# A change to a kernel

A Trainium2 kernel in raw Bass. Each change is traced through the code before it is run; then its result is given, and at the end why.

## The inputs

From the reference program:

~~~python
D_MODEL = 2048
BATCH = 1
SEQ = 512
DEPTH = 1
HG_HEADS = 8
HG_HEAD_DIM = 128
HG_WIDTH = HG_HEADS * HG_HEAD_DIM
ML_HEADS = 4
ML_QK_DIM = 128
ML_V_DIM = 256
ML_QK_WIDTH = ML_HEADS * ML_QK_DIM
ML_V_WIDTH = ML_HEADS * ML_V_DIM
ML_CONV = 4
CHUNK = 64
D_FF = 5632
FFN_CONV = 3
EPS = 1e-6
SPLIT_SIZES = (HG_WIDTH, HG_WIDTH, HG_WIDTH, HG_WIDTH, 2 * ML_QK_WIDTH, ML_V_WIDTH, ML_V_WIDTH, ML_HEADS, ML_HEADS, D_MODEL, D_MODEL)
IN_WIDTH = sum(SPLIT_SIZES)
FG_OFFSET = sum(SPLIT_SIZES[:8])
kernel_name = "hybrid_hgrn2_mlstm_convffn_block"
_drawn_inputs = setup_inputs
def setup_inputs(seed: int = 0) -> dict:
    key = jax.random.key(seed)
    ks = jax.random.split(key, 24)
    f32 = jnp.float32
    def nrm(k, shape, scale):
        return jax.random.normal(k, shape, f32) * scale
    def gains(k, shape):
        return 1.0 + nrm(k, shape, 0.05)
    b_in = nrm(ks[6], (DEPTH, IN_WIDTH), 0.02)
    b_in = b_in.at[:, FG_OFFSET:FG_OFFSET + ML_HEADS].add(jnp.linspace(3.0, 6.0, ML_HEADS, dtype=f32))
    return {
        "x": nrm(ks[0], (BATCH, SEQ, D_MODEL), 1.0),
        "norm_mix_pre": gains(ks[1], (DEPTH, D_MODEL)),
        "norm_mix_post": gains(ks[2], (DEPTH, D_MODEL)),
        "norm_ffn_pre": gains(ks[3], (DEPTH, D_MODEL)),
        "norm_ffn_post": gains(ks[4], (DEPTH, D_MODEL)),
        "w_in": nrm(ks[5], (DEPTH, D_MODEL, IN_WIDTH), D_MODEL ** -0.5),
        "b_in": b_in,
        "hg_lb_logits": nrm(ks[7], (DEPTH + 1, HG_WIDTH), 0.1),
        "hg_norm": gains(ks[8], (DEPTH, HG_WIDTH)),
        "ml_conv_w": nrm(ks[9], (DEPTH, ML_CONV, 2 * ML_QK_WIDTH), ML_CONV ** -0.5),
        "ml_conv_b": nrm(ks[10], (DEPTH, 2 * ML_QK_WIDTH), 0.02),
        "ml_norm": gains(ks[11], (DEPTH, ML_V_WIDTH)),
        "w_up_a": nrm(ks[12], (DEPTH, HG_WIDTH, D_MODEL), HG_WIDTH ** -0.5),
        "w_up_b": nrm(ks[13], (DEPTH, ML_V_WIDTH, D_MODEL), ML_V_WIDTH ** -0.5),
        "w_out": nrm(ks[14], (DEPTH, D_MODEL, D_MODEL), D_MODEL ** -0.5),
        "ffn_w_gate": nrm(ks[15], (DEPTH, D_MODEL, D_FF), D_MODEL ** -0.5),
        "ffn_w_up": nrm(ks[16], (DEPTH, D_MODEL, D_FF), D_MODEL ** -0.5),
        "ffn_conv_w": nrm(ks[17], (DEPTH, FFN_CONV, D_FF), FFN_CONV ** -0.5),
        "ffn_conv_b": nrm(ks[18], (DEPTH, D_FF), 0.02),
        "ffn_w_down": nrm(ks[19], (DEPTH, D_FF, D_MODEL), D_FF ** -0.5),
    }
def setup_inputs(seed=0):
    import zlib
    import numpy as np
    out = dict(_drawn_inputs(seed))
    spreads = {}
    factors = {'hg_lb_logits': 6.629, 'ml_conv_b': 6.63, 'ffn_conv_b': 4.901}
    for name, (base, spread) in spreads.items():
        noise = np.random.default_rng([zlib.crc32(name.encode()), seed]).standard_normal(out[name].shape)
        drawn = base * np.exp(spread * noise) if base else spread * noise
        out[name] = __import__('jax').numpy.asarray(drawn.astype(out[name].dtype))
    for name, factor in factors.items():
        out[name] = (out[name] * factor).astype(out[name].dtype)
    return out
~~~

## The kernel

This version passes the check below. Parts that the changes do not touch are left out, as marked.

~~~python
from contextlib import ExitStack
import concourse.bass as bass
from concourse import mybir
ALU = mybir.AluOpType
ACT = mybir.ActivationFunctionType
AX = mybir.AxisListType
F32 = mybir.dt.float32
F32R = mybir.dt.float32r
ds = bass.ds
P = 128
D = 2048
T = 512
# ... lines 13 to 19 left out
FG = 4
# ... lines 21 to 59 left out
FF_STEPS = FT // FG
LAST = FF_STEPS - 1
PAIRS = 4
HALF = KT // 2
# ... lines 64 to 66 left out
D1, D2, D3, D4, D5, D6, D7 = range(11, 18)
DOWN = 10
# ... lines 69 to 72 left out
HALF_TIME = [(2, G1), (2, G5), (2, G6), (2, G2), (2, G7), (2, G3), (0, D7), (2, G4), (1, D7),
             (3, G1), (3, G5), (3, G6), (3, G2), (3, G7), (3, G3), (0, D1), (3, G4), (1, D1)]
FIRST = OPENING + [(1, q) for q in (G6, G7, G3, G4)] + HALF_TIME
BOTH = [(0, G1), (0, G5), (0, G6), (0, G3), (0, D5), (0, G7), (0, D6), (0, G2), (1, D5), (0, G4), (1, D6), (0, D3),
        (1, G1), (1, D3), (1, G2), (0, D4), (1, G5), (1, G6), (0, D2), (1, G7), (1, G3), (1, D4), (1, G4), (1, D2)]
MIDDLE = BOTH + HALF_TIME
# ... lines 79 to 81 left out
DOWNS = [op for op in MIDDLE if op[1] > DOWN]
DOWN_X = len([op for op in BOTH if op[1] > DOWN])
# ... lines 84 to 96 left out
            ((3, A22),), ((0, B21Y), (0, B22X), (1, B11X)), ((0, B22Y), (2, A21), (0, B11X)), ((1, B11Y), (0, B12X)),
            ((2, A11), (3, A12)), ((1, B12Y),), ((0, B11Y), (1, B22Y), (1, B21Y), (3, A21)), ((0, B12Y), (1, A12), (1, B22X)))
LANDINGS_FIRST = (((2, A22),), ((0, A11), (1, A21), (1, B12X)), ((1, A11), (2, A12)), ((0, A12), (1, A22), (3, A11)),
                  ((0, A22), (3, A22)), ((0, B22X), (1, B11X)), ((2, A21), (0, B11X)), ((0, B12X),),
                  ((2, A11), (3, A12)), ((0, A21),), ((3, A21),), ((1, A12), (1, B22X)))
CELL_AFTER = {(0, S1): (-1, 3, G2), (0, S2): (-1, 3, G4), (0, S4): (-1, 1, D1), (0, LO1): (-1, 3, G6),
              (0, V2): (0, 0, G5), (0, LO6): (0, 0, G3), (1, V2): (0, 0, G6),
              (1, LO1): (0, 1, D5), (1, LO2): (0, 0, D3), (1, S1): (0, 0, G4), (1, S2): (0, 1, D6), (1, S4): (0, 1, G1),
              (2, S1): (0, 1, D4), (2, S2): (0, 1, G4), (2, S4): (0, 1, G3),
              (3, LO1): (0, 0, D7), (3, S2): (0, 2, G3), (3, S4): (0, 1, D7)}
CELL_AFTER_FIRST = {(1, S1): (0, 0, G3), (1, S2): (0, 0, G2), (1, S4): (0, 0, G7), (2, S1): (0, 0, G4)}
CELL_AFTER_FINAL = {(3, LO1): (0, 0, D2), (3, S1): (0, 1, G6), (3, S4): (0, 2, G1)}
SUMS = ((0, S1), (0, S3), (0, S2), (0, S4), (0, V1), (0, V2), (1, V1), (1, V2), (0, V4), (1, S1), (1, S2), (1, S4), (1, S3), (1, V4),
        (2, S1), (2, S2), (2, S4), (2, S3), (0, V3), (1, V3), (3, S1), (3, S2), (3, S4), (3, S3))
SUMS_FIRST = ((0, S1), (0, S2), (0, S4), (0, S3), (1, S1), (1, S2), (1, S4), (1, S3),
              (2, S1), (2, S3), (2, S2), (2, S4)) + SUMS[18:]
SUMS_AT = {0: ((0, S4),), 1: ((0, V1),), 2: ((0, V2),), 5: ((1, V1),), 6: ((1, V2),), 12: ((0, V4),),
           13: ((1, S1),), 14: ((1, S2),), 15: ((1, S4),), 16: ((1, S3),), 18: ((1, V4),), 22: ((2, S1),), 23: ((2, S2),),
           24: ((2, S4),), 25: ((2, S3),), 26: ((0, V3),), 29: ((1, V3),), 31: ((3, S1),), 32: ((3, S2),), 33: ((3, S4),),
           34: ((3, S3),), 37: ((4, S1),), 40: ((4, S3),), 41: ((4, S2),)}
SUMS_AT_FIRST = {12: ((2, S1),), 13: ((2, S3), (2, S2)), 14: ((2, S4),)}
SUMS_AT_FINAL = {29: ((3, S1),), 30: ((3, S2),), 31: ((3, S4),), 32: ((3, S3),)}
ACT_ORDER = (D5, D6, D3, D4, D2, D7, D1)
ACT_SUMS = (S1, S2, S4, S3)
ACT_SUM_AT = {0: S1, 1: S2, 3: S4, 27: S3}
# ... lines 122 to 130 stand in the diff
OPENING_BANKS = (4, 6, 5, 7, 6, 6, 4, 4, 4)
HALVES = ((0, 1), (2, 3))
OUT_HALVES = ((2, (0, 1), 0), (3, (0, 1), 2), (2, (2, 3), 4), (3, (2, 3), 2))
OUT_AT = {(block, n): 8 + 2 * k + s for k, (block, tiles, _) in enumerate(OUT_HALVES) for s, n in enumerate(tiles)}
OUT_BANK = {(block, n): bank + s for block, tiles, bank in OUT_HALVES for s, n in enumerate(tiles)}
PB = 0
PB_GATES = 56
PLB = 88
PHG = 104
PML = 112
PCB = 120
PCW = 128
PFB = 160
PFW0 = 204
PFW1 = 256
def build(nc, x, norm_mix_pre, norm_mix_post, norm_ffn_pre, norm_ffn_post, w_in, b_in, hg_lb_logits, hg_norm,
          ml_conv_w, ml_conv_b, ml_norm, w_up_a, w_up_b, w_out, ffn_w_gate, ffn_w_up, ffn_conv_w, ffn_conv_b,
          ffn_w_down, out):
    x_d = x.rearrange("b t d -> (b t) d")
    out_d = out.rearrange("b t d -> (b t) d")
    def ktiles(w):
        return w.rearrange("l (j p) n -> p (l j) n", p=P)
    w_in_d, w_out_d, w_gate_d, w_up_d, w_down_d = map(ktiles, (w_in, w_out, ffn_w_gate, ffn_w_up, ffn_w_down))
    up_a_d, up_b_d = ktiles(w_up_a), ktiles(w_up_b)
    def row_on_all(v, a, n):
        return v[0:1, a:a + n].broadcast_to([P, n])
    gates_d = nc.dram_tensor("merge_gates", (2, KT, P, T), F32).ap()
# ... lines 158 to 164 stand in the diff
        def sem(name):
            return ctx.enter_context(nc.semaphore(name))
        small = sb("small", [P, 264])
        m_prev = sb("m_prev", [ML_H, TT + 1])
        ident = sb("ident", [P, P])
        here = nc.sbuf_base
        sb("to_line", [P, (-here % LINE) // 4])
        assert nc.sbuf_base % LINE == 0
        with ExitStack() as over:
            h_both = over.enter_context(nc.sbuf_tensor("h", [P, 2, KT, T], F32R))
            h_hi, h_lo = h_both[:, 0, :, :], h_both[:, 1, :, :]
        with ExitStack() as over:
            hl_flat = over.enter_context(nc.sbuf_tensor("hl", [P, 2 * KT * T], F32R))
        h_rows = sb("h_rows", [P, 2 * KT * T])
        with ExitStack() as over:
            raw = over.enter_context(nc.sbuf_tensor("raw", [P, RING, U], F32))
            w_hi, w_lo = (over.enter_context(nc.sbuf_tensor(n, [P, RING, U], F32R)) for n in ("w_hi", "w_lo"))
        with ExitStack() as over:
            cells = over.enter_context(nc.sbuf_tensor("cells", [P, 12, HALF * P], F32))
        with ExitStack() as over:
            cell_parts = over.enter_context(nc.sbuf_tensor("cell_parts", [P, 12, HALF * P], F32R))
        quads = sb("quads", [P, 6, HALF * P])
        with ExitStack() as over:
            op_ring = over.enter_context(nc.sbuf_tensor("op_ring", [P, 3, 2, HALF * P], F32R))
        sum_ring = sb("sum_ring", [P, 3, 2, HALF * P])
# ... lines 190 to 276 left out
        D2_ = D // 2
        LEFT, RIGHT = slice(0, D2_), slice(D2_, D)
        rows_t3 = ar(32, 2 * D2_).rearrange("p (n d) -> p n d", n=2)
        Q = HALF * P
        op_hi, op_lo = ([op_ring[:, s, part, :] for s in range(3)] + [op_3[:, part * Q:(part + 1) * Q]] for part in range(2))
        op_sum = [sum_ring[:, s, 1, :] for s in range(3)] + [ar(68, Q)]
        SUM1, SUM2 = quads[:, 5, :], quads[:, 4, :]
        places = [cells[:, s, :] for s in range(12)] + [ar(60 + 4 * s, Q) for s in range(3)]
        places_parts = [cell_parts[:, s, :] for s in range(12)] + [more_parts[:, s * Q:(s + 1) * Q] for s in range(3)]
        cell_rows, cell_lo = ([t[s] for s in PLACES] for t in (places, places_parts))
        hi_cells = [places_parts[s] for s in HI_PLACES]
        early_rows, early_lo = ({q: t[:, 12288 + Q * k:12288 + Q * (k + 1)] for k, q in enumerate((G1, G2))} for t in (h_rows, hl_flat))
        tail_raw, tail_lo, tail_hi = ([t[:, q * Q:(q + 1) * Q] for t in ts for q in range(4)] for ts in (
            (h_rows[:, 0:4096], ar(16, 4096)), (hl_flat[:, 0:4096], h_t2), (h_t1, hl_flat[:, 4096:8192])))
        act_rows = ar(48, 6 * T).rearrange("p (r n t) -> p r n t", r=6, n=2)
        act_lo = act_rows_parts[:, :].rearrange("p (r n t) -> p r n t", r=6, n=2)
        act_hi = act_parts[:, :].rearrange("p (s n t) -> p s n t", s=2, n=2)
        AR11, AR21, AR12, AR22, AR5, AR6 = range(6)
        ACT_ROW = {D5: AR21, D6: AR5, D3: AR6, D4: AR22, D2: AR12, D7: AR5, D1: AR6}
        ACT_HI = {D5: 0, D6: 1, D3: 0, D4: 1, D2: 0, D7: 1, D1: 0}
        a0 = 72 * KB
        ff_pad = arena[:, a0:a0 + 2 * (T + 2)].rearrange("p (s t) -> p s t", s=2)
        a0 += 2 * (T + 2)
        ff_x = arena[:, a0:a0 + 3 * T].rearrange("p (s t) -> p s t", s=3)
        X1, X2, X3 = range(3)
        a0 += 3 * T
# ... lines 303 to 313 stand in the diff
        x1_last = cells[:, 2:4, :].rearrange("p s d -> p (s d)")
        z_gain = cells[:, 8:10, :].rearrange("p s d -> p (s d)")
        z_junk = stage[:, 0, :]
        z_last = [cell_rows[(1, 2)[d // 2]][:, 512 * (d % 2):512 * (d % 2) + 512] for d in range(4)]
        lb = small[:, 0:8]
        omlb = small[:, 8:16]
        lb_t = small[:, 16:40]
        gbias = small[:, 72:73]
        cols = small[:, 128:176].rearrange("p (n k c) -> p n k c", n=TT, k=3)
        ss = small[:, 176:192]
        ms = small[:, 192:200]
        rstd = small[:, 200:208]
        neg_half = small[:, 208:216]
        dec = small[:, 216:232].rearrange("p (h c) -> p h c", c=2)
        den = small[:, 232:240]
        ones_col = small[:, 240:242]
        decm = small[:, 250:254]
        ss2 = small[:, 260:264]
        ps = ctx.enter_context(nc.psum_tensor("ps", [P, 8, 512], F32))
        def bank2(b, h):
            return ps[:, b:b + 2, :].rearrange("p b c -> p (b c)").rearrange("p (h c) -> p h c", h=h)
        hT_, hA_, hO_ = bank2(0, HG_H), bank2(2, HG_H), bank2(4, HG_H)
        mX = [ps[:, h, 0:ML_AUG] for h in range(ML_H)]
        HALF_V = ML_D // 2
        mN = [[(ps[:, 4 + h, 0:ML_AUG], slice(0, ML_AUG))] for h in range(2)]
        mN += [[(ps[:, 6, HALF_V * h:HALF_V * (h + 1)], slice(0, HALF_V)),
# ... lines 340 to 383 left out
        read_back = [sem(f"read_back{s}") for s in range(4)]
# ... lines 385 to 392 left out
        y_gate_loaded, y_hi, y_lo = sem("y_gate_loaded"), sem("y_hi"), sem("y_lo")
        qk_conv_done, qk_ready = sem("qk_conv_done"), sem("qk_ready")
        rows_exp, cols_turned, rows_ready = (sem(n) for n in ("rows_exp", "cols_turned", "rows_ready"))
        ml_keys_ready, ml_scores_done, ml_exponents, ml_weights_ready, ml_weights_masked, ml_scores_ready, ml_queries_ready, ml_weighted_keys = (sem(n) for n in ("ml_keys_ready", "ml_scores_done", "ml_exponents", "ml_weights_ready", "ml_weights_masked", "ml_scores_ready", "ml_queries_ready", "ml_weighted_keys"))
        ml_out_done, ml_new_state = (sem(n) for n in ("ml_out_done", "ml_new_state"))
        ml_h_low, ml_h_ready, ml_squares, ml_ms_ready, ml_rstd_ready, ml_normed, ml_out_turned, ml_out_kept = (sem(n) for n in ("ml_h_low", "ml_h_ready", "ml_squares", "ml_ms_ready", "ml_rstd_ready", "ml_normed", "ml_out_turned", "ml_out_kept"))
        mg_used = sem("mg_used")
        up_evac = sem("up_evac")
        m_ready, m_hi, m_lo = sem("m_ready"), sem("m_hi"), sem("m_lo")
        o_tok_done = sem("o_tok_done")
        o_evac = sem("o_evac")
        o_sq = sem("o_sq")
        x2_loaded = sem("x2_loaded")
        wg_loaded, wg_split, mem_zero, decay_kept, hg_sums = (sem(n) for n in ("wg_loaded", "wg_split", "mem_zero", "decay_kept", "hg_sums"))
        mix_ms_ready, mix_rstd_ready, x1_ready = (sem(n) for n in ("mix_ms_ready", "mix_rstd_ready", "x1_ready"))
        g_post_loaded = sem("g_post_loaded")
        turned2, th_rest = sem("turned2"), sem("th_rest")
        neg_ready = sem("neg_ready")
        cell_landed = quad_landed + raw_loaded + [tile_stored[2], x_loaded[0], tile_stored[3], x_loaded[1]]
        loads_before = [IN_PAIRS] * 4 + [0] * 2 + [(U_OUT + NU_OUT) // RING] * 2 + [tiles_stored(2) // 16 + 1, TT // 2] * 2
        ff_tap, ff_chain, ff_conv, ff_gelu, ff_mul = (sem(n) for n in ("ff_tap", "ff_chain", "ff_conv", "ff_gelu", "ff_mul"))
        act_summed, act_hi_ready, act_lo_ready = sem("act_summed"), sem("act_hi_ready"), sem("act_lo_ready")
        dn_evac, tail_done, down_evac = sem("dn_evac"), sem("tail_done"), sem("down_evac")
        acc_added = [sem(f"acc_added{n}") for n in range(STAGES)]
        acc_joined = sem("acc_joined")
# ... lines 418 to 423 stand in the diff
                engine.wait_ge(signal, count)
        def opening(i, p):
            return isinstance(i, int) and (i, p) == (0, 0)
        def early(i, x, q):
            return isinstance(i, int) and (i, x) == (0, 1) and q in (G1, G2)
        def ops_before(i):
            return IN_OPS if isinstance(i, int) and i == 0 else IN_OPS + OPS * i - LATE
        def sequence(i):
            if isinstance(i, int):
                return FIRST if i == 0 else FINAL if i == LAST else MIDDLE
            return MIDDLE
        def at_op(i, pos):
            n = len(sequence(i))
            return (i, pos) if pos < n else (i + 1, pos - n)
        def done(i, x, q):
            return ops_before(i) + sequence(i).index((x, q)) + 1
        def pair_before(i, p):
            return (i, p - 1) if p else (i - 1, 3)
        def hi_slot(i, pos):
            return (pos + 1) % 3 if isinstance(i, int) and i == 0 else pos % 3
        def later_by(i):
            return LATE if isinstance(i, int) and i == 0 else 0
        def cell_of(i, key):
            if isinstance(i, int) and i == 0 and key in CELLS_OPENING:
                return CELLS_OPENING[key]
            return CELLS_FINAL[key] if isinstance(i, int) and i == LAST and key in CELLS_FINAL else CELLS[key]
# ... lines 450 to 455 left out
        def summed(i, key):
            if isinstance(i, int) and i in (0, LAST):
# ... lines 458 to 460 left out
        def cell_free(engine, i, key):
# ... lines 462 to 465 left out
            after = CELL_AFTER_FIRST if ints and i == 0 else CELL_AFTER_FINAL if ints and i == LAST else {}
# ... lines 467 to 476 left out
            return IN_PARTS + 3 * (PAIRS * i + p) + order.index(q) + 1
        def folded(i, p, q):
            order = FOLD_OPENING if opening(i, p) else FOLD_ORDER[p]
            return IN_FOLDS + 4 * (PAIRS * i + p) + order.index(q) + 1
        def tile_ends(i, p):
            return G2 if p == 0 and not opening(i, p) else G3
        def bank_of(p, q):
            return {G5: 6, G3: 6, G2: 7}.get(q, 4 + p % 2)
        def source_of(x, q):
            return (x, {G1: A11, G2: A12, G4: A22, G5: S1, G6: S2, G3: S4, G7: A21,
                        D5: B12Y, D6: V2, D3: B22Y, D4: V2, D2: B21Y, D7: B22X, D1: B11X}[q])
        def sum_of(x, q):
            return (x, {G5: S1, G6: S2, G3: S4, G7: S3, D5: V1, D6: V2, D4: V4, D7: V3}[q])
        def lo_of(i, x, q):
            if q == G1 and not early(i, x, q):
                return (x, LO1)
            if q == G2 and (x == 1 and not early(i, x, q) or opening(i, x)):
                return (x, LO2)
            return (x, LO6) if q == D6 else None
        def down_index(i, b, q):
            return len(DOWNS) * i - DOWN_X + DOWNS.index((b, q))
        def act_index(i, q):
            return 7 * i - 5 + ACT_ORDER.index(q) + 1
        def act_sum_index(i, s):
            return 4 * i - 3 + ACT_SUMS.index(s) + 1
# ... lines 502 to 508 stand in the diff
        LAST_COLS = ((0, 1), (1, 3), (3, 4))
        TILE_BANKS = ((0, 2, 6, 4), (1, 3, 7, 5))
        @block.sync
        def _(sp):
            def load(u, s, src):
                sp.wait_ge(lo_ready, u + 1)
                j, n = src.shape[1], src.shape[2]
                sp.dma_start(raw[:, s, :].rearrange("p (j n) -> p j n", j=j), src).then_inc(raw_loaded[s], 16)
                assert j * n == U
            def columns(first, units, w, c0, width=P):
                with sp.Fori(0, units // 2) as i:
                    for s in range(2):
                        load(first + 2 * i + s, s, w[:, :, ds(c0 + width * (2 * i + s), width)])
            def blocks(first, n, w, c0):
                with sp.Fori(0, n) as i:
                    for q in range(4):
                        load(first + 4 * i + q, q % 2, w[:, 4 * q:4 * q + 4, ds(c0 + 512 * i, 512)])
            def load_x(t):
                sp.wait_ge(xn_ready, t + 1)
                sp.dma_start(n_x[:, t % 2, :], x_d[t * P:(t + 1) * P, :]).then_inc(x_loaded[t % 2], 16)
            def load_i(i, q):
                load(U_I + 4 * i + q, q % 2, w_in_d[:, 4 * q:4 * q + 4, C_I + 512 * i:C_I + 512 * i + 512])
            sp.dma_start(gain_rows[0:P:32, :], norm_mix_pre.rearrange("l (r c) -> (l r) c", r=4)).then_inc(gain_loaded, 16)
            sp.dma_start(n_x[:, 0, 0:D // 2], x_d[0:P, 0:D // 2]).then_inc(x_first, 16)
            sp.dma_start(n_x[:, 0, D // 2:D], x_d[0:P, D // 2:D]).then_inc(x_loaded[0], 16)
# ... lines 534 to 542 left out
            def load_in_quads(r):
                g, pair = group_of(r)
                c = GROUP_COLUMNS[g] + 2 * P * pair
                for part, n, k, sums, lo in ((A22, 1, 1, 1, P4), (A11, 0, 0, 3, P1), (A21, 1, 0, 3, None), (A12, 0, 1, 4, P2)):
# ... lines 547 to 552 left out
                    src = w_in_d[:, HALF * k:HALF * (k + 1), c + P * n:c + P * n + P]
                    sp.dma_start(quads[:, part, :].rearrange("p (j n) -> p j n", j=HALF), src).then_inc(quad_landed[part], 16)
# ... lines 555 to 567 left out
            sp.dma_start(f_all, proj_d[W_F, :, :, :].rearrange("m p t -> p m t")).then_inc(read_back[0], 16)
# ... lines 569 to 571 left out
            sp.dma_start(q_all, proj_d[W_Q, :, :, :].rearrange("m p t -> p m t")).then_inc(read_back[1], 16)
# ... lines 573 to 575 left out
            sp.dma_start(v_hg, v_d.rearrange("n p c -> p n c")).then_inc(read_back[2], 16)
# ... lines 577 to 588 left out
            def load_quad(i, p, part):
                w = w_gate_d if p % 2 == 0 else w_up_d
                n, k = {A22: (1, 1), A21: (1, 0), A11: (0, 0), A12: (0, 1)}[part]
                src = w[:, HALF * k:HALF * (k + 1), (FG * i + 2 * (p // 2) + n) * P:(FG * i + 2 * (p // 2) + n + 1) * P]
                sem_, count = landed(i, (p, part))
                sp.dma_start(cell_rows[cell_of(i, (p, part))].rearrange("p (j n) -> p j n", j=HALF), src).then_inc(sem_, 16)
            def load_down(i, b, part):
# ... lines 596 to 598 left out
                src = w_down_d[:, f:f + 2, c:c + 512]
                sem_, count = landed(i, (b, part))
                sp.dma_start(cell_rows[CELLS[b, part]].rearrange("p (j n) -> p j n", j=2), src).then_inc(sem_, 16)
# ... lines 602 to 619 left out
            for k, q in enumerate((G1, G2)):
                sp.dma_start(early_rows[q].rearrange("p (j n) -> p j n", j=HALF), w_up_d[:, HALF * k:HALF * (k + 1), 0:P])\
                    .then_inc(read_back[3], 16)
            store_x1(3)
            def step_loads(i):
                later, last = i > 0, i == LAST
                if later:
# ... lines 627 to 632 left out
                    after_op(i, 0, D5)
# ... lines 634 to 636 left out
                    after_op(i, 0, D6)
# ... lines 638 to 640 left out
                    after_op(i, 1, D3)
# ... lines 642 to 657 left out
                if later:
                    after_op(i, 0, D4)
# ... lines 660 to 666 left out
                if not last:
                    after_op(i, 1, G6)
                    load_down(i, 0, B12X)
                    if later:
                        after_op(i, 0, D2)
# ... lines 672 to 677 left out
                if later:
                    after_op(i, 1, D2)
# ... lines 680 to 691 left out
                after_op(i, 2, G2)
                load_quad(i + 1, 0, A11)
                after_op(i, 2, G7)
                load_down(i, 0, B11X)
                after_sum(i, 1, V3)
                load_quad(i + 1, 0, A21)
                after_op(i, 2, G4)
                load_quad(i + 1, 0, A22)
                after_op(i, 3, G1)
                load_down(i, 1, B11X)
                after_sum(i, 3, S3)
                load_quad(i + 1, 0, A12)
                after_op(i, 3, G5)
                load_down(i + 1, 1, B11Y)
                after_op(i, 3, G7)
                load_down(i + 1, 0, B11Y)
                after_op(i, 3, G3)
                load_down(i + 1, 0, B12Y)
                after_op(i, 0, D1)
                load_down(i + 1, 0, B22Y)
            for i in range(FF_STEPS):
                step_loads(i)
            def gone(p, q):
                sp.wait_ge(op_done, done(LAST, p, q))
            def fetch_tail(group, d):
# ... lines 717 to 746 stand in the diff
            for k, (a, b) in enumerate(LAST_COLS):
                sp.wait_ge(fin_done_dve, b)
                sp.dma_start(out_d[3 * P:, 512 * a:512 * b], acc[3][:, 512 * a:512 * b]).then_inc(out_stored, 16)
            sp.wait_ge(out_stored, 16 * 3)
            for n in range(STAGES):
                sp.wait_ge(acc_added[n], all_added(n) + 16)
        @block.tensor
        def _(pe):
            pe.sem_inc(unit_done, RING)
            pe.sem_inc(turned, 8)
            for credit in (hg_scores_done, hg_out_done, ml_scores_done):
                pe.sem_inc(credit, 1)
            def split_ready(u, part):
                if part == 0:
                    pe.wait_ge(hi_ready, u + 1)
                else:
                    pe.wait_ge(lo_ready, u + 1 + RING)
            def cm_unit(u, n, s, b0=6, k_hi=h_hi, k_lo=h_lo):
                pe.wait_ge(cm_evac, n + 1)
                w = [t[:, s, :].rearrange("p (j n) -> p j n", j=KT) for t in (w_hi, w_lo)]
                split_ready(u, 0)
                for k in (k_hi, k_lo):
                    for j in range(KT):
                        pe.matmul(ps[:, b0 + s, :], w[0][:, j, :], k[:, j, :], start=(k is k_hi and j == 0), stop=False)
                split_ready(u, 1)
# ... lines 772 to 939 left out
            for i in range(TT):
# ... lines 941 to 956 left out
                if i == 0:
                    pe.wait_ge(read_back[2], 16)
# ... lines 959 to 1068 left out
            def turn_pieces(r):
# ... lines 1070 to 1076 left out
                if q in (G1, G2):
                    pe.wait_ge(xn_ready, 2 + TT + n + 1)
                    rows = x_rows[:, n, LEFT if q == G1 else RIGHT]
                elif q == G5:
                    pe.wait_ge(xn_left, 2 + n + 1)
                    rows = x_rows[:, 2 + n, LEFT]
                elif q == G3:
                    pe.wait_ge(xn_ready, 2 + TT + 2 + n + 1)
                    rows = x_rows[:, 2 + n, RIGHT]
                elif q == G6:
                    pe.wait_ge(h_summed, T_OPS + 2 + 2 * n)
                    rows = x_rows[:, n, LEFT]
# ... lines 1089 to 1091 left out
                else:
                    pe.wait_ge(h_summed, T_OPS + 5 + n)
                    rows = x_rows[:, n, RIGHT]
# ... lines 1095 to 1134 left out
            def times_h(i, x, q, pos, bank, between=None, middle=None):
                o = ops_before(i) + pos
                src, apart = source_of(x, q), lo_of(i, x, q)
                part_hi = hi_cells[hi_slot(i, pos)].rearrange("p (j n) -> p j n", j=HALF)
                part_lo = early_lo[q] if early(i, x, q) else cell_lo[cell_of(i, src if apart is None else apart)]
# ... lines 1140 to 1185 left out
            def down(i, b, q, pos):
                o, m = ops_before(i) + pos, down_index(i, b, q)
                bank = 2 * (DOWNS.index((b, q)) % 2)
# ... lines 1189 to 1194 left out
                past(pe, dn_evac, 2 * (m - 1))
# ... lines 1196 to 1250 left out
            with pe.Fori(1, LAST) as i:
                ff_step(i)
            ff_step(LAST)
# ... lines 1254 to 1267 left out
            TAIL_OPS = ops_before(LAST) + len(FINAL)
            pe.wait_ge(dn_evac, 2 * len(DOWNS) * LAST)
            pe.wait_ge(act_lo_ready, ACT_END + 1)
            for d in range(4):
# ... lines 1272 to 1274 left out
                elif d == 3:
                    pe.wait_ge(halves_added, folded(LAST, 3, G4))
# ... lines 1277 to 1291 left out
        def _(act):
# ... lines 1293 to 1379 left out
            def tile_steps(g, m):
                steps = (2, 1, 2, 1, 2, 1)
                return 8 * sum(steps[:g]) + steps[g] * m
# ... lines 1383 to 1453 left out
            act.wait_ge(read_back[0], 16)
# ... lines 1455 to 1600 left out
            def hi(i, pos):
# ... lines 1602 to 1608 left out
                if early(i, x, q):
                    act.wait_ge(read_back[3], 32)
                elif q in (G1, G2, G4, D1, D2, D3):
# ... lines 1612 to 1625 left out
                cols = slice(TH, T) if q == G4 else slice(0, T)
                act.copy(to[:, cols], ps[:, bank, cols]).then_inc(product_copied, 1)
            def first_tap(i, p, n):
                t = FG * i + 2 * (p // 2) + n
                act.wait_ge(halves_added, folded(i, p, G4 if n else tile_ends(i, p)))
                if isinstance(i, int) and i == 0:
                    act.wait_ge(turned2, len(TURNS))
                else:
                    act.wait_ge(op_done, done(i, 1, D5 if p == 0 else D2))
                act.activation(act_rows[:, p:p + 2, n, :], ff_pad[:, n, 2:2 + T].rearrange("p (h t) -> p h t", h=2), ACT.Identity,
                               scale=prm[:, ds(PFW1 + FT + t, 1)], bias=prm[:, ds(PFB + t, 1)]).then_inc(ff_tap, 1)
            def gelu(i, p, n):
                act.wait_ge(ff_conv, FG * i + 2 * (p // 2) + n + 1)
                act.activation(act_rows[:, p:p + 2, n, :], act_rows[:, p:p + 2, n, :], ACT.Gelu_apprx_tanh).then_inc(ff_gelu, 1)
            def rows_hi(i, q):
                if q in (D5, D6, D3, D7):
                    act.wait_ge(act_summed, act_sum_index(i, {D5: S1, D6: S2, D3: S4, D7: S3}[q]))
                else:
                    act.wait_ge(ff_mul, FG * i + (2 if q == D1 else 0))
                if q in (D5, D6):
                    act.wait_ge(op_done, done(i - 1, 1, D1 if q == D5 else D7))
                elif q in (D3, D4, D2) or not (isinstance(i, int) and i == 0):
                    act.wait_ge(op_done, done(i, 1, {D3: D5, D4: D6, D2: D3, D7: D4, D1: D2}[q]))
                source = {D7: AR5, D1: AR11}.get(q, ACT_ROW[q])
                act.copy(act_hi[:, ACT_HI[q], :, :], act_rows[:, source, :, :]).then_inc(act_hi_ready, 1)
            def down_copy(i, b, q):
# ... lines 1652 to 1659 stand in the diff
                if k + 2 < len(ops) or ops is not FINAL:
                    hi(i, k + 2)
                x, q = ops[k - 1] if k else (None, None)
                if q in (G1, G5, G6, G4) and not opening(i, x):
                    keep_product(i, x, q, bank_of(x, q))
                elif k and q > DOWN:
                    down_copy(i, x, q)
                if k > 1 and ops[k - 2] in ((0, tile_ends(i, 0)), (2, tile_ends(i, 2))):
                    first_tap(i, ops[k - 2][0], 0)
                elif k > 1 and ops[k - 2] in ((0, G4), (2, G4)) and not opening(i, ops[k - 2][0]):
                    first_tap(i, ops[k - 2][0], 1)
                if at_ in ACT_HI_AT and (ops is MIDDLE or at_ < len(BOTH)) or ops is FIRST and at_ in (28, 35):
                    rows_hi(i, ACT_HI_AT[at_])
                if k > 3 and ops[k - 4] in ((0, tile_ends(i, 0)), (2, tile_ends(i, 2))):
                    gelu(i, ops[k - 4][0], 0)
                elif k > 3 and ops[k - 4] in ((0, G4), (2, G4)):
                    gelu(i, ops[k - 4][0], 1)
            def tail_rows_hi(f):
                if f == 0:
                    act.wait_ge(ff_mul, FG * LAST + 2)
                    act.wait_ge(op_done, done(LAST, 1, D3))
                    act.copy(act_lo[:, AR5:AR6 + 1, :, :], act_rows[:, AR11:AR21 + 1, :, :]).then_inc(act_hi_ready, 1)
                else:
                    n = f - 2
                    act.wait_ge(ff_mul, FG * LAST + f + 1)
                    act.wait_ge(op_done, done(LAST, 1, D2))
                    act.copy(act_hi[:, :, n, :], act_rows[:, AR12:AR22 + 1, n, :]).then_inc(act_hi_ready, 1)
            def tail_part_hi(group, d):
                act.wait_ge(*tail_landed(group, d))
                act.wait_ge(op_done, done(LAST, 3, G2 if group else G5))
# ... lines 1690 to 1763 left out
            with act.Fori(1, LAST) as i:
                down_copy(i - 1, 1, D1)
                for k in range(OPS):
                    interval(i, k)
            down_copy(LAST - 1, 1, D1)
            for k in range(len(FINAL) + 1):
                interval(LAST, k)
# ... lines 1771 to 1781 left out
            def final_square(n, d):
# ... lines 1783 to 1787 left out
                act.activation(z_junk, acc[n][:, 512 * d:512 * d + 512], ACT.Square,
                               accum_out=ss[:, 4 * n + d:4 * n + d + 1]).then_inc(fin_squares, 1)
            def final_scale(n):
                act.wait_ge(fin_rstd_ready, n + 1)
                act.wait_ge(fin_gain_dve, (7, 8, 12)[n])
                act.activation(acc[n], acc[n], ACT.Copy, scale=rstd[:, n:n + 1]).then_inc(fin_scaled, 1)
# ... lines 1794 to 1804 left out
        def _(pool):
# ... lines 1806 to 1822 left out
            for t in range(TT):
# ... lines 1824 to 1826 left out
                if t in (1, 2):
                    for tile, r0, src in rows[:6] if t == 1 else rows[6:]:
                        pool.dma_start(prow[r0:r0 + src.shape[0], tile, :], src).then_inc(prm_loaded, 16)
# ... lines 1830 to 1881 left out
            with pool.Fori(0, 4) as i:
                for s in range(2):
                    pool.wait_ge(mg_used, 2 * i + s + 1)
                    for g in range(2):
                        pool.dma_start(m_gates[:, s, g, :, :], gates_d[g, ds(2 * (2 * i + s), 2), :, :]
                                       .rearrange("d p t -> p d t")).then_inc(tile_loaded[s], 16)
            pool.wait_ge(mg_used, 2 + 8)
            pool.wait_ge(m_lo, 1 + KT)
            pool.dma_start(g_post, row_on_all(norm_mix_post, 0, D)).then_inc(g_post_loaded, 16)
            for n in range(TT):
                pool.wait_ge(o_evac, 4 + 2 * n + 1)
                pool.dma_start(x_rows[:, n, :], x_d[n * P:(n + 1) * P, :]).then_inc(x2_loaded, 16)
            pool.dma_start(g_pre2, row_on_all(norm_ffn_pre, 0, D)).then_inc(x2_loaded, 16)
            def row_power(what, n):
                if what == "mix":
                    pool.wait_ge(mix_ms_ready, n + 1)
                    power(1, n).then_inc(mix_rstd_ready, 1)
                else:
                    pool.wait_ge(ms_ready, 1 + TT + n + 1)
                    power(1, 4 + n).then_inc(rstd_ready, 1)
            for what, n in (("mix", 0), ("mix", 1), ("x1", 0), ("x1", 1), ("mix", 2), ("mix", 3), ("x1", 2), ("x1", 3)):
                row_power(what, n)
            pool.wait_ge(o_evac, 4 + 16)
            pool.memset(ff_pad[:, :, 0:2], 0.0).then_inc(consts, 1)
            def add_product(i, b, q):
                m = DOWNS.index((b, q))
# ... lines 1908 to 1922 stand in the diff
                pool.dma_start(out_d[n * P:(n + 1) * P, :], acc[n], accum_op=ALU.add).then_inc(acc_added[n], 16)
            def final_power(n):
                pool.wait_ge(fin_ms_ready, n + 1)
                power(1, n).then_inc(fin_rstd_ready, 1)
            final_power(0)
            final_power(1)
            final_add(0)
            final_add(1)
            final_power(2)
            final_add(2)
            final_power(3)
        @block.vector
        def _(dve):
            for s_, n in ((lo_ready, RING), (xn_ready, 2), (h_lo_ready, 4), (tok_evac, 4), (ms_ready, 1), (hg_ms_ready, 1),
                          (y_lo, 1), (qk_conv_done, 1), (ml_ms_ready, 1), (ml_h_ready, 1), (mg_used, 2), (up_evac, 2), (halves_added, FOLDS),
                          ):
                dve.sem_inc(s_, n)
            def split_lo(u, rnd, s):
                dve.wait_ge(hi_ready, u + 1)
                dve.tensor_tensor(w_lo[:, s, :], raw[:, s, :], f32(w_hi[:, s, :]), ALU.subtract).then_inc(lo_ready, 1)
            made = [0]
            def then(ins):
                made[0] += 1
                ins.then_inc(dve_step, 1)
                dve.wait_ge(dve_step, made[0])
# ... lines 1948 to 1951 left out
            def row_scale(t, src, gain, to, a):
                dve.wait_ge(rstd_ready, t + 1)
                dve.scalar_tensor_tensor(out=to, in0=src, scalar=rstd[:, a:a + 1], in1=gain, op0=ALU.mult,
# ... lines 1955 to 2119 left out
            def in_fold_of(r, n, t, x, y):
                s = 2 * (r % 2) + n
                past(dve, tile_stored[s], 16 * (r // 2))
# ... lines 2123 to 2186 left out
            def hg_queries(i):
# ... lines 2188 to 2190 left out
                if i == 0:
                    dve.wait_ge(read_back[1], 16)
# ... lines 2193 to 2498 left out
            def rows_sum(i, s):
# ... lines 2500 to 2504 left out
                if s in (S2, S4):
                    dve.wait_ge(op_done, done(i - 1, 1, D7 if s == S2 else D1))
                elif s == S3 and not (isinstance(i, int) and i == 0):
                    dve.wait_ge(op_done, done(i, 1, D6))
                dve.tensor_tensor(act_rows[:, to, :, :], act_rows[:, a, :, :], act_rows[:, b, :, :],
                                  ALU.add if s == S1 else ALU.subtract).then_inc(act_summed, 1)
            def rows_lo(i, q):
                dve.wait_ge(act_hi_ready, act_index(i, q))
                if q == D1 and not (isinstance(i, int) and i == 0):
                    dve.wait_ge(op_done, done(i, 1, D3))
                source = AR11 if q == D1 else ACT_ROW[q]
# ... lines 2516 to 2571 left out
            def t3_rows(n):
                dve.wait_ge(xn_ready, 2 + TT + 4)
                dve.wait_ge(xn_left, 2 + 2)
                dve.tensor_tensor(rows_t3[:, n, :], x_rows[:, 2 + n, RIGHT], x_rows[:, 2 + n, LEFT], ALU.subtract).then_inc(h_summed, 1)
            def t2_rows(n):
                dve.wait_ge(h_summed, T_OPS + 1 + 2 * n)
                dve.wait_ge(turned2, 2)
                dve.tensor_tensor(x_rows[:, n, LEFT], rows_t3[:, n, :], x_rows[:, n, LEFT], ALU.add).then_inc(h_summed, 1)
            def t4_rows(n):
                dve.wait_ge(h_summed, T_OPS + 2 + 2 * n)
                dve.wait_ge(turned2, 4)
                dve.tensor_tensor(x_rows[:, n, RIGHT], x_rows[:, n, RIGHT], x_rows[:, n, LEFT], ALU.subtract).then_inc(h_summed, 1)
            weight_sum(0, (0, S1))
            weight_sum(0, (0, S2))
            x1_scale_half(2, LEFT, xn_left)
            x1_ms(3)
            lo(0, 2)
            x1_scale_half(3, LEFT, xn_left)
            x1_scale_half(2, RIGHT, xn_ready)
            weight_sum(0, (0, S4))
            x1_scale_half(3, RIGHT, xn_ready)
# ... lines 2593 to 2623 left out
            with dve.Fori(1, LAST) as i:
# ... lines 2625 to 2634 left out
            def tail_part_lo(group, d):
                s = 4 * group + d
                dve.wait_ge(op_hi_ready, ops_before(LAST) + len(FINAL) + s + 1)
# ... lines 2638 to 2640 left out
            def join_first(n):
                e, p5 = joined_parts[n]
                dve.wait_ge(read_back[n], 16 + 16 * 6)
                join(acc[n][:, RIGHT], e)
                dve.wait_ge(acc_joined, 2 * n + 1)
                join(acc[n][:, RIGHT], p5)
            def join_second(n, part):
                e, p5 = joined_parts[n]
                if part == 0:
                    join(acc[2 + n][:, RIGHT], e)
                elif part == 1:
                    dve.wait_ge(acc_joined, 4 + 3 * n + 1)
                    join(acc[2 + n][:, LEFT], acc[2 + n][:, RIGHT])
                else:
                    join(acc[2 + n][:, RIGHT], p5)
            for k in range(len(FINAL) + 1):
                interval(LAST, k)
# ... lines 2658 to 2669 left out
            def down_tile(n, d):
# ... lines 2671 to 2673 left out
                part = acc[n][:, 512 * d:512 * d + 512]
                dve.tensor_tensor(part, part, ps[:, TILE_BANKS[n % 2][d], :], ALU.add).then_inc(down_evac, 1)
            def gain_dve(n, d, to=None):
                dve.wait_ge(fin_squares, 2 * d + n + 1 if n < 2 else 4 * n + d + 1)
                part = acc[n][:, 512 * d:512 * d + 512]
# ... lines 2679 to 2684 left out
            def last_gain(d):
                dve.wait_ge(acc_joined, 10)
                dve.wait_ge(down_evac, 12 + d + 1)
                dve.tensor_tensor(z_last[d], acc[3][:, 512 * d:512 * d + 512], z_gain[:, 512 * d:512 * d + 512], ALU.mult)\
                    .then_inc(fin_gain_dve, 1)
            def last_rows():
                dve.wait_ge(fin_rstd_ready, 3 + 1)
                dve.wait_ge(fin_gain_dve, 16)
                dve.wait_ge(read_back[3], 48)
                for d in range(4):
                    cols = slice(512 * d, 512 * d + 512)
                    dve.scalar_tensor_tensor(out=acc[3][:, cols], in0=z_last[d], scalar=rstd[:, 3:4],
# ... lines 2697 to 2732 left out
def kernel(**inputs):
# ... lines 2734 to 2738 left out
    for name in _INS:
        a = np.ascontiguousarray(inputs[name])
        arrays[f"in_{name}"] = a
        args.append(nc.dram_tensor(f"in_{name}", a.shape, mybir.dt.from_np(a.dtype), kind="ExternalInput").ap())
    args.append(nc.dram_tensor("out", _OUT_SHAPE, F32, kind="ExternalOutput").ap())
# ... lines 2744 to 2746 left out
~~~

## The check

Each version is built for the chip and then run in the instruction-level simulator with its race detector on. The run must end, and the outputs must be finite and agree with the reference within bounds. A version can fail by a data race, a semaphore race, a deadlock, NaN or inf, wrong values, a read of memory that it has not written, or a refusal by the build. The simulator fills memory that was never written with NaN and refuses most reads of bytes that still belong to an earlier tile.

## Change 1, to the kernel above

~~~diff
--- before.py
+++ after.py
@@ -122,9 +122,6 @@
 ACT_HI_AT = {1: D5, 2: D6, 9: D3, 11: D4, 14: D2, 28: D7, 35: D1}
 ACT_LO_AT = {2: D5, 4: D6, 9: D3, 13: D4, 16: D2, 28: D7, 36: D1}
 STAGES = 3
-C11, E, C12, C21, C22, C5 = range(6)
-SUMS_OF = {D1: (C11, E), D2: (C11,), D6: (E,), D3: (C12,), D4: (C21,), D7: (C22,), D5: (C5,)}
-OPENED_BY = {C11: (0, D1), E: (0, D1), C22: (0, D7), C12: (1, D3), C21: (1, D4), C5: (1, D5)}
 TURNS = (G1, G1, G2, G2, G5, G5, G3, G3, G6, G6, G7, G7, G4, G4)
 TURN_BANKS = (0, 6, 4, 0, 2, 0, 2, 0, 2, 0, 2, 0, 2, 0)
 TURN_AFTER = (None, None, None, 0, None, 3, 4, 5, 6, 7, 8, 9, 10, 11)
@@ -158,7 +155,7 @@
     proj_d = nc.dram_tensor("projections", (W_GA, 8, P, T), F32).ap()
     v_d = nc.dram_tensor("hg_values", (TT, P, HG_W), F32).ap()
     x1_d = nc.dram_tensor("x1_rows", (P, D), F32).ap()
-    products_d = nc.dram_tensor("down_products", (6, 2, P, 2, 512), F32).ap()
+    products_d = nc.dram_tensor("down_products", (7, 2, P, 2, 512), F32).ap()
     with ExitStack() as ctx:
         def sb(name, shape, dt=F32):
             return ctx.enter_context(nc.sbuf_tensor(name, shape, dt))
@@ -303,11 +300,7 @@
         stage = arena[:, a0:a0 + STAGES * T].rearrange("p (s t) -> p s t", s=STAGES)
         a0 += STAGES * T
         assert a0 == 88 * KB + 4 and a0 + 4 * KB <= ARENA
-        def adds(s, slots):
-            return sum(len(SUMS_OF[DOWNS[u // 2][1]]) for u in slots if u % STAGES == s)
-        STAGE_STEP = [adds(s, range(2 * len(DOWNS))) for s in range(STAGES)]
-        STAGE_FIRST = [adds(s, range(2 * DOWN_X, 2 * len(DOWNS))) for s in range(STAGES)]
-        STAGE_FINAL = [adds(s, range(2 * DOWN_X)) for s in range(STAGES)]
+        STAGE_FIRST, STAGE_STEP, JOIN_USES = (3, 2, 3), (10, 9, 9), (3, 3, 2)
         acc = [h_rows[:, 12288 + D * n:12288 + D * (n + 1)] for n in range(2)] + [h_rows[:, 8192 + D * n:8192 + D * (n + 1)] for n in range(2)]
         JOIN_CELLS = ((2, 6), (0, 7))
         joined_parts = [[cell_rows[c] for c in JOIN_CELLS[n]] for n in range(2)]
@@ -418,6 +411,7 @@
         z_gain_loaded = sem("z_gain_loaded")
         fin_squares, fin_ms_ready, fin_rstd_ready, fin_gain_dve, fin_done_dve, out_stored = (sem(n) for n in ("fin_squares", "fin_ms_ready", "fin_rstd_ready", "fin_gain_dve", "fin_done_dve", "out_stored"))
         fin_scaled = sem("fin_scaled")
+        products_joined = sem("products_joined")
         block = ctx.enter_context(nc.Block())
         def past(engine, signal, count):
             if not isinstance(count, int) or count > 0:
@@ -502,7 +496,7 @@
         ACT_END = 7 * LAST
         TAIL_SIGNALS = ((0, 2), (1, 3), (2, 3), (5, 1), (6, 2), (7, 1), (9, 1), (11, 2))
         def all_added(s):
-            return 16 * (STAGE_FIRST[s] + STAGE_STEP[s] * (LAST - 1) + STAGE_FINAL[s])
+            return 16 * (STAGE_FIRST[s] + STAGE_STEP[s] * (LAST - 1) + (7, 7, 6)[s])
         def tail_landed(group, d):
             c, loads = TAIL_SIGNALS[4 * group + d]
             return cell_landed[c], 16 * (loads_before[c] + len(LANDINGS_FIRST[c]) + len(LANDINGS[c]) * (LAST - 1) + loads + 1)
@@ -717,30 +711,32 @@
                 src = w_down_d[:, FG * LAST + 2 * group:FG * LAST + 2 * group + 2, 512 * d:512 * d + 512]
                 sp.dma_start(tail_raw[4 * group + d].rearrange("p (j n) -> p j n", j=2), src).then_inc(tail_landed(group, d)[0], 16)
             def product_back(n, q, to):
-                sp.dma_start(to, products_d[q, n, :, :, :].rearrange("p b c -> p (b c)")).then_inc(read_back[n], 16)
+                sp.dma_start(to, products_d[q - D1, n, :, :, :].rearrange("p b c -> p (b c)")).then_inc(read_back[n], 16)
             gone(2, G7)
             for s in range(STAGES):
                 sp.wait_ge(acc_added[s], all_added(s))
-            product_back(0, E, joined_parts[0][0])
-            product_back(0, C5, joined_parts[0][1])
+            sp.wait_ge(products_joined, 32)
+            product_back(0, D6, joined_parts[0][0])
+            product_back(0, D5, joined_parts[0][1])
             gone(2, G4)
-            product_back(1, E, joined_parts[1][0])
+            product_back(1, D6, joined_parts[1][0])
             gone(3, G1)
             for d in range(4):
                 fetch_tail(0, d)
             gone(3, G5)
-            product_back(1, C5, joined_parts[1][1])
+            product_back(1, D5, joined_parts[1][1])
             gone(3, G6)
             for d in range(4):
                 fetch_tail(1, d)
             gone(3, G7)
+            sp.wait_ge(products_joined, 64)
             for n in range(2):
-                product_back(n, C11, acc[n][:, LEFT])
-                product_back(n, C12, acc[n][:, RIGHT])
+                product_back(n, D2, acc[n][:, LEFT])
+                product_back(n, D3, acc[n][:, RIGHT])
             gone(3, G3)
             for n in range(2):
-                product_back(n, C21, acc[2 + n][:, LEFT])
-                product_back(n, C22, acc[2 + n][:, RIGHT])
+                product_back(n, D4, acc[2 + n][:, LEFT])
+                product_back(n, D7, acc[2 + n][:, RIGHT])
             gone(3, G4)
             sp.dma_start(z_gain, row_on_all(norm_ffn_post, 0, D)).then_inc(z_gain_loaded, 16)
             sp.dma_start(x1_last, x1_d).then_inc(read_back[3], 16)
@@ -1652,8 +1648,8 @@
                 m = DOWNS.index((b, q))
                 act.wait_ge(op_done, done(i, b, q))
                 for n in range(2):
-                    s = (2 * m + n) % STAGES
-                    past(act, acc_added[s], 16 * (STAGE_FIRST[s] + STAGE_STEP[s] * (i - 1) + adds(s, range(2 * m + n))))
+                    use, s = (2 * m + n) // STAGES, (2 * m + n) % STAGES
+                    past(act, acc_added[s], 16 * (STAGE_FIRST[s] + STAGE_STEP[s] * (i - 1) + use))
                     act.copy(stage[:, s, :], ps[:, 2 * (m % 2) + n, :]).then_inc(dn_evac, 1)
             def interval(i, k):
                 ops, at_ = sequence(i), k + later_by(i)
@@ -1908,15 +1904,24 @@
                 for n in range(2):
                     s = (2 * m + n) % STAGES
                     pool.wait_ge(dn_evac, 2 * down_index(i, b, q) + n + 1)
-                    for a in SUMS_OF[q]:
-                        dst, src = products_d[a, n, :, b, :], stage[:, s, :]
-                        if (i, q) == OPENED_BY[a]:
-                            pool.dma_start(dst, src).then_inc(acc_added[s], 16)
-                        else:
-                            pool.dma_start(dst, src, accum_op=ALU.add).then_inc(acc_added[s], 16)
+                    dst, src = products_d[q - D1, n, :, b, :], stage[:, s, :]
+                    if i == (0 if q in (D1, D7) else 1):
+                        pool.dma_start(dst, src).then_inc(acc_added[s], 16)
+                    else:
+                        pool.dma_start(dst, src, accum_op=ALU.add).then_inc(acc_added[s], 16)
+            def join_products(q):
+                for s in range(STAGES):
+                    pool.wait_ge(acc_added[s], all_added(s) if q == D2 else
+                                 16 * (STAGE_FIRST[s] + STAGE_STEP[s] * (LAST - 1) + JOIN_USES[s]))
+                for n in range(2):
+                    dst, src = products_d[q - D1, n, :, :, :], products_d[0, n, :, :, :]
+                    pool.dma_start(dst, src, accum_op=ALU.add, max_dma_last_dim=4096).then_inc(products_joined, 16)
             for i in range(FF_STEPS):
                 for b, q in DOWNS[DOWN_X if i == 0 else 0:DOWN_X if i == LAST else len(DOWNS)]:
+                    if (i, b, q) == (LAST, 1, D2):
+                        join_products(D6)
                     add_product(i, b, q)
+            join_products(D2)
             def final_add(n):
                 pool.wait_ge(fin_scaled, n + 1)
                 pool.wait_ge(tile_stored[n], tiles_stored(n) + 16)
~~~

### Trace

1. The diff, in order.
   - `C11..C5`, `SUMS_OF` and `OPENED_BY` go.
   - `products_d` grows from 6 to 7 DRAM buffers.
   - The computed `STAGE_*` counts become constants, and `JOIN_USES` is new.
   - A semaphore `products_joined` is added.
   - `all_added` takes the constants `(7, 7, 6)`.
   - SP's `product_back` indexes by `q - D1`, with two new waits, on `products_joined` 32 and 64.
   - `down_copy` computes `use` directly.
   - Pool's `add_product` issues one DMA per half, and `join_products` adds buffer 0 to the D6 and D2 buffers.

2. Buffers. D1..D7 are 11..17, so `q - D1` gives 0..6, inside 7 buffers. No SBUF or PSUM allocation changes.

3. Stage counts. `DOWNS` is (0,D5), (0,D6), (1,D5), (1,D6), (0,D3), (1,D3), (0,D4), (0,D2), (1,D4), (1,D2), (0,D7), (1,D7), (0,D1), (1,D1). That makes 14 ops and `DOWN_X` = 10. Slots u = 0..27 split modulo 3 into 10, 9, 9. The first step has u = 20..27 with stages 2,0,1,2,0,1,2,0, giving 3,2,3. The final step has u = 0..19, giving 7,7,6. All three constants agree, and each DMA now adds one 16 per use.

4. `down_copy`. At i = 0, u = 20: use 6, s 2, threshold 16*(3-9+6) = 0. At u = 21: 3-10+7 = 0. At u = 23: 3-9+7 = 1, which is u = 20's DMA. At i = 1, u = 0: s 0, 3 uses, all of the first step. At i = 10, u = 19: 2+81+6 = 89 earlier uses of stage 1. Each copy waits for every earlier DMA of its stage, so a stage is not overwritten while it is being read.

5. Who opens each product? D1 and D7 are first met at i = 0 (m = 10..13), and D2..D6 at i = 1. The condition `i == (0 if q in (D1, D7) else 1)` matches, for b = 0 and b = 1 apart. No accumulation reads unwritten DRAM. Repeated accumulations of one product use the same u in each step, hence the same stage. ACT's wait on `acc_added[s]`, then `dn_evac`, then Pool's wait put each after the previous one's completion. That matters because the Trainium skill's DMA page says an accumulate does not hold its bytes between read and write. Closed.

6. Values. The old E was D1+D6 and the old C11 was D1+D2. The D6 join and the D2 join rebuild those. D1 is last added at i = 9, since the final step stops at m = 9. C12, C21, C22 and C5 are simply D3, D4, D7 and D5. The algebra is preserved.

7. Are D1 and D6 complete at the first join? It stands before (10,1,D2), m = 9, u = 18. The D6 slots are 2, 3, 6 and 7. For u = 0..7 the uses are 3 (0,3,6), 3 (1,4,7) and 2 (2,5), which equals `JOIN_USES`. The threshold also contains all uses through step 9, hence every D1. Later increments on one stage cannot be issued until the earlier ones completed, so these waits have a single meaning.

8. Is D2 complete at the second join? `join_products(D2)` waits `all_added(s)`: the (7,7,6) uses cover u = 18 and 19, the last D2 halves. Its source, buffer 0, is only read by both joins, so reading it twice conflicts with nothing. The destinations are buffers 5 and 1, which are distinct.

9. Operand legality. Both operands of a join are fp32 DRAM, `[P, 2, 512]`, contiguous and of equal shape. It is issued from Pool, where the Trainium skill's DMA page places accumulation. Whether the builder takes `max_dma_last_dim=4096` for this shape is not shown; nothing printed speaks against it.

10. Can SP hang? Pool reaches the D6 join once step 10's early products are in, and the joins wait for nothing from SP's later loads. SP's wait for 64 follows `gone(3, G7)`. The D2 join needs only `acc_added`, which SP already required earlier at `gone(2, G7)`. No cycle appears.

11. What does `sp.wait_ge(products_joined, 32)` mean? Four DMAs increment this one semaphore: D6 n=0, D6 n=1, D2 n=0, D2 n=1, 16 each. Intended: 32 is the two D6 joins. Does anything make the D6 joins complete before Pool issues the D2 joins? Between them Pool runs `add_product(LAST, 1, D2)`, which waits on `dn_evac`, and then waits on the three `acc_added`. No engine but SP waits on `products_joined`, and nothing Pool waits for depends on that SP wait.

12. Could SP's position save it? Before the wait SP requires `acc_added[s] >= all_added(s)`, exactly the condition that lets Pool issue the D2 joins. SP and Pool are therefore released together. The D2 increments can arrive while SP stands at 32, for example 16 from D6 n=0 and 16 from D2 n=0, with D6 n=1 unfinished. SP then reads `products_d[D6 - D1, ...]` while a join may still write it.

13. Does queue order close that? The `acc_added` DMAs of u = 18 and 19 were issued after the D6 joins on Pool's queue. The Trainium skill's DMA page calls the increment a strongly ordered write behind earlier writes of its SDMA engine, which may protect the silicon. The same page warns that when two DMAs in flight share a semaphore, a wait for less than their total can pass before the first has fully landed, and says the ordering an author has is the completion semaphore, not a shared queue. A detector that orders by semaphores sees none here.

14. The surrounding code gives a hint. `join_first` waits `16 + 16 * 6` on `read_back[n]`, all six loads, even for parts fetched early. `x_first` is kept apart from `x_loaded[0]` for two loads issued back to back on one queue. Partial counts over several in-flight DMAs are avoided in those places.

15. The wait for 64 is the full total and is sound; the D6 data would be ordered there, but `product_back(0, D6, ...)` is issued earlier.

16. Weighing: counts, openings, bounds and sums hold. The one fault is the partial wait at 32, which increments of the D2 joins can meet. It exists in the ordering graph on any schedule, and the possible DRAM race on buffer 5 follows from it. The forecast is a semaphore race, with a residual chance that the detector accepts Pool queue order.

Verdict before the run: it fails with a semaphore race (chance of passing: 27 in 100).

### Result

The version passed the check.

## Why change 1 passed

A near version was refused by the build:

~~~text
AssertionError: dma_start(accum_op=add): each DMA descriptor would accumulate 8192 source elements, over the DGE compute engine's limit of 2048 (NEURON_ISA_TPB_DMA_MAX_CCE_ELEMENT); on TRN2 such a descriptor aborts, hangs or returns wrong sums. Pass max_dma_last_dim=8192 (bytes) or smaller to split the rows.
  line 2749, in kernel: build(nc, *args)
  line 1800, in build: @block.gpsimd
  line 1922, in _: join_products(D6)
  line 1918, in join_products: pool.dma_start(dst, src, accum_op=ALU.add).then_inc(products_joined, 16)
~~~

From that version to this one:

~~~diff
--- before.py
+++ after.py
@@ -1916,5 +1916,5 @@
                 for n in range(2):
                     dst, src = products_d[q - D1, n, :, :, :], products_d[0, n, :, :, :]
-                    pool.dma_start(dst, src, accum_op=ALU.add).then_inc(products_joined, 16)
+                    pool.dma_start(dst, src, accum_op=ALU.add, max_dma_last_dim=4096).then_inc(products_joined, 16)
             for i in range(FF_STEPS):
                 for b, q in DOWNS[DOWN_X if i == 0 else 0:DOWN_X if i == LAST else len(DOWNS)]:
~~~

The place most easily broken is the new join in `join_products`. Source and destination are whole contiguous fp32 blocks, `products_d[q - D1, n, :, :, :]`, of 128 * 2 * 512 = 131072 elements. The near version lacked only `max_dma_last_dim=4096`. The build then found 8192 elements per descriptor, which equals 131072 / 16, against a limit of 2048. With the argument a descriptor holds at most 4096 bytes, or 1024 fp32 elements. The message states this rule, and the Trainium skill's DMA page also gives 2048 as the CCE maximum.

The second risk is `sp.wait_ge(products_joined, 32)`. SP first waits for `all_added(s)` on every stage. For stages 0 and 1 that includes the last D2 additions, u = 18 and 19, which Pool issues after both D6 joins. The same page says that SWDGE posts +1 from all 16 engines, and that each +1 is a strongly ordered write landing after every earlier write of its engine. The full count on `acc_added[0]` therefore places both D6 joins, with their 32, before the read. The D2 joins can only raise a count already met. That the checker follows the same order is likely; the pass does not print its reasoning.

On a chip. No chip run of this version is shown, and a pass in the simulator leaves that open.

The trace in hindsight. Step 13 went wrong. It quoted the strongly ordered increment, then set it aside with "A detector that orders by semaphores sees none here", an assumption about the checker. Steps 12 and 16 rest on it. The mix of 16 from D6 n=0 and 16 from D2 n=0 cannot be what releases SP. The loop `sp.wait_ge(acc_added[s], all_added(s))` stands before the wait for 32, and the u = 18 addition counted there was issued after both D6 joins. Carrying the full-count rule through that loop would have shown it. The warning about shared semaphores concerns a wait that nothing else backs.

Step 9 passed over the operand that decided the build. It said of `max_dma_last_dim=4096` only that nothing speaks against it, without forming 131072 / 16 = 8192 elements or comparing with the 2048 limit of the DMA page. The stage counts, the opening writes, the `JOIN_USES` count and the algebra in steps 3 to 8 hold on recount.

To carry over. For a new accumulating DMA over a large contiguous block, compare the elements per descriptor with the 2048 limit. Before calling a partial wait on a shared semaphore a race, check whether an earlier wait on the same engine already takes the full count of a later SWDGE DMA.
